# A change to a kernel

A Trainium2 kernel in Tile. Each change is traced through the code before it is run; then its result is given, and at the end why.

## The inputs

From the reference program:

~~~python
D_MODEL = 1024
BATCH = 1
SEQ = 512
DEPTH = 2
N_EVEN = (DEPTH + 1) // 2
N_ODD = DEPTH // 2
EPS = 1e-6
GLA_HEADS = 4
GLA_DK = 64
GLA_DV = 128
GLA_RANK = 16
GLA_TAU = 16.0
GLA_CHUNK = 64
GLA_QK = GLA_HEADS * GLA_DK
GLA_V = GLA_HEADS * GLA_DV
SWA_HEADS = 8
SWA_KV_HEADS = 2
SWA_HEAD_DIM = 64
SWA_GROUP = SWA_HEADS // SWA_KV_HEADS
WINDOW = 128
SWA_BLOCK = 128
SWA_Q = SWA_HEADS * SWA_HEAD_DIM
SWA_KV = SWA_KV_HEADS * SWA_HEAD_DIM
N_BUCKETS = 32
MAX_DISTANCE = 128
IN_SPLITS = (GLA_QK, GLA_QK, GLA_V, GLA_V, GLA_RANK, SWA_Q, SWA_KV, SWA_KV)
IN_COLS = GLA_QK + GLA_QK + GLA_V + GLA_V + GLA_RANK + SWA_Q + SWA_KV + SWA_KV
MIX_OUT = GLA_V + SWA_Q
POOL_WINDOWS = (2, 4, 8, 16)
POOL_GROUP = D_MODEL // 4
D_FF = 4 * D_MODEL
kernel_name = "hybrid_gla_swa_pool_adaln"
_drawn_inputs = setup_inputs
def setup_inputs(seed: int = 0) -> dict:
    key = jax.random.key(seed)
    ks = jax.random.split(key, 17)
    f32 = jnp.float32
    nrm = lambda k, s: jax.random.normal(k, s, f32)
    return {
        "x": nrm(ks[0], (BATCH, SEQ, D_MODEL)),
        "c": nrm(ks[1], (BATCH, D_MODEL)),
        "norm_w": 1.0 + 0.05 * nrm(ks[2], (DEPTH, 2, D_MODEL)),
        "ada_w": nrm(ks[3], (DEPTH, 2, D_MODEL, 3 * D_MODEL)) * (0.5 * D_MODEL ** -0.5),
        "ada_b": 0.01 * nrm(ks[4], (DEPTH, 2, 3 * D_MODEL)),
        "attn_w_in": nrm(ks[5], (N_EVEN, D_MODEL, IN_COLS)) * D_MODEL ** -0.5,
        "gla_w_gate": nrm(ks[6], (N_EVEN, GLA_RANK, GLA_QK)) * GLA_RANK ** -0.5,
        "gla_b_gate": 0.1 * nrm(ks[7], (N_EVEN, GLA_QK)),
        "gla_norm_w": 1.0 + 0.05 * nrm(ks[8], (N_EVEN, GLA_DV)),
        "attn_sinks": 0.5 * nrm(ks[9], (N_EVEN, SWA_HEADS)),
        "attn_w_out": nrm(ks[10], (N_EVEN, MIX_OUT, D_MODEL)) * MIX_OUT ** -0.5,
        "rel_bias": 0.5 * nrm(ks[11], (N_BUCKETS, SWA_HEADS)),
        "pool_w": nrm(ks[12], (N_ODD, 4, POOL_GROUP, POOL_GROUP)) * POOL_GROUP ** -0.5,
        "pool_scale": 1.0 + 0.1 * nrm(ks[13], (N_ODD, D_MODEL)),
        "mlp_w1": nrm(ks[14], (DEPTH, D_MODEL, D_FF)) * D_MODEL ** -0.5,
        "mlp_w2": nrm(ks[15], (DEPTH, D_FF, D_MODEL)) * D_FF ** -0.5,
        "final_norm_w": 1.0 + 0.05 * nrm(ks[16], (D_MODEL,)),
    }
def setup_inputs(seed=0):
    import zlib
    import numpy as np
    out = dict(_drawn_inputs(seed))
    spreads = {}
    factors = {'gla_b_gate': 7.136,
     'gla_norm_w': 7.063,
     'attn_sinks': 8.0,
     'rel_bias': 2.931,
     'pool_scale': 3.237}
    for name, (base, spread) in spreads.items():
        noise = np.random.default_rng([zlib.crc32(name.encode()), seed]).standard_normal(out[name].shape)
        drawn = base * np.exp(spread * noise) if base else spread * noise
        out[name] = __import__('jax').numpy.asarray(drawn.astype(out[name].dtype))
    for name, factor in factors.items():
        out[name] = (out[name] * factor).astype(out[name].dtype)
    return out
~~~

## The kernel

This version passes the check below. Parts that the changes do not touch are left out, as marked.

~~~python
import math
from contextlib import ExitStack
import numpy as np
import concourse.bass as bass
import concourse.tile as tile
from concourse import mybir
from concourse.masks import make_identity
from concourse._compat import with_exitstack
F32 = mybir.dt.float32
F32R = mybir.dt.float32r
I32 = mybir.dt.int32
AF = mybir.ActivationFunctionType
ALU = mybir.AluOpType
AX = mybir.AxisListType
P = 128
T = 512
D = 1024
ND = D // P
NT = T // P
FF = 4096
FC = 512
NFC = FF // FC
EPS = 1e-6
LR = 384
RAW = 1024
HALF = T // 2
# ... lines 27 to 43 left out
def _bands():
    bands = np.zeros((P, 4, HALF), np.float32)
# ... lines 46 to 54 left out
class _InOrder:
    def __init__(self, tc, engine):
        self.tc, self.engine = tc, engine
# ... lines 58 to 61 left out
def trunk(ctx: ExitStack, tc: tile.TileContext, ins, out):
    nc = tc.nc
    V, S, G, TE = nc.vector, nc.scalar, nc.gpsimd, nc.tensor
    PSUM = bass.MemoryType.PSUM
    const = ctx.enter_context(tc.tile_pool(name="const", bufs=1))
    xpool = ctx.enter_context(tc.tile_pool(name="xpool", bufs=1))
    h_a = ctx.enter_context(tc.tile_pool(name="h_a", bufs=1))
    wraw = ctx.enter_context(tc.tile_pool(name="wraw", bufs=4))
    wsplit = ctx.enter_context(tc.tile_pool(name="wsplit", bufs=4))
# ... lines 71 to 73 left out
    ps_tp = ctx.enter_context(tc.tile_pool(name="ps_tp", bufs=1, space=PSUM))
# ... lines 75 to 77 left out
    def nm(s):
        uid[0] += 1
        return f"{s}_{uid[0]}"
    def mm_ps():
        return ps_mm.tile([P, 512], F32, tag="mm", name=nm("mm"))
    def sc_ps():
        return ps_sc.tile([P, 512], F32, tag="sc", name=nm("sc"))
    def tp_ps():
        return ps_tp.tile([P, 512], F32, tag="tp", name=nm("tp"))
    def po_ps():
        return ps_po.tile([P, 512], F32, tag="po", name=nm("po"))
    def ad_ps():
        return ps_ad.tile([P, 512], F32, tag="ad", name=nm("ad"))
    def wk(tag, shape, dt=F32, bufs=None):
        kw = {} if bufs is None else {"bufs": bufs}
        return work.tile(list(shape), dt, tag=tag, name=nm(tag), **kw)
    HALVES = (slice(0, HALF), slice(HALF, T))
    Q = _InOrder(tc, nc.sync)
    c_sb = const.tile([P, ND], F32, name="c_sb")
    Q.dma_start(c_sb, ins["c"][0].rearrange("(p k) -> p k", p=P))
    first = ExitStack()
    fpool = first.enter_context(tc.tile_pool(name="first", bufs=1))
    big = lambda name: fpool.tile([P, D], F32, tag="big", name=nm(name), bufs=14)
    wv00 = ins["ada_w"][0, 0].rearrange("(p k) n -> p k n", p=P)
    def ada_loads(j0, nj):
        w = nj * P
        kt_ = 1024 // (2 * w)
        tiles = []
        for k0 in range(0, ND, kt_):
            rv = big("adaw").rearrange("p (s k n) -> p s k n", s=2, k=kt_)
            for s in range(2):
                c0 = 1024 * s + j0 * P
                Q.dma_start(rv[:, s], wv00[:, k0 : k0 + kt_, c0 : c0 + w])
            tiles.append(rv)
        return tiles
    ada_first = ada_loads(0, 1)
    xin = [big("xin") for tb in range(NT)]
    for tb in range(NT):
        Q.dma_start(xin[tb], ins["x"][0, P * tb : P * tb + P, :])
    ident = const.tile([P, P], F32, name="ident")
    make_identity(nc, ident)
    rows = wk("acc", (P, T))
    rows_b, rows_v = rows[:, 0:P], rows[0:11, P : 2 * P]
    nc.scalar.dma_start(rows_b[0:96], ins["ada_b"].rearrange("l s (j p) -> (l s j) p", p=P))
    nc.scalar.dma_start(rows_b[96:P], ins["norm_w"].rearrange("l s (j p) -> (l s j) p", p=P))
    G.dma_start(rows_v[0:8], ins["pool_scale"].rearrange("l (j p) -> (l j) p", p=P))
    G.dma_start(rows_v[8:9], ins["gla_norm_w"])
    G.dma_start(rows_v[9:11], ins["gla_b_gate"].rearrange("l (j p) -> (l j) p", p=P))
    inv_d = const.tile([P, P], F32, name="inv_d")
    G.memset(inv_d, 1.0 / D)
    inv_v = const.tile([P, P], F32, name="inv_v")
    G.memset(inv_v, 1.0 / P)
    one_col = const.tile([P, 63], F32, name="one_col")
    G.memset(one_col, 0.0)
    G.memset(one_col[:, 31:32], 1.0)
    eps = const.tile([P, 1], F32, name="eps")
    G.memset(eps, EPS)
    S.preload_act_table_set("natural_log_exp_and_others")
    sc = const.tile([P, ND], F32, name="sc")
    ec = const.tile([P, ND], F32, name="ec")
    S.activation(ec, c_sb, AF.Exp, scale=-1.0)
    V.tensor_scalar(ec, ec, 1.0, None, op0=ALU.add)
    V.reciprocal(ec, ec)
    V.tensor_tensor(sc, c_sb, ec, op=ALU.mult)
    cols_b = const.tile([P, 96], F32, name="cols_b")
    cols_n = const.tile([P, 32], F32, name="cols_n")
    tp = tp_ps()[:, 0:P]
    TE.transpose(tp, rows_b, ident)
    S.copy(cols_b, tp[:, 0:96])
    V.tensor_scalar(cols_n, tp[:, 96:P], -0.5, None, op0=ALU.mult)
    cols_v = const.tile([P, 11], F32, name="cols_v")
    tp = po_ps()
    TE.transpose(tp[:, 0:11], rows_v, ident[0:11, 0:11])
    S.copy(cols_v, tp[:, 0:11])
    V.tensor_scalar(cols_v[:, 8:9], cols_v[:, 8:9], -0.5, None, op0=ALU.mult)
    gnw = cols_v[:, 8:9]
    bgate = lambda j: cols_v[:, 9 + j : 10 + j]
    x = [xpool.tile([P, T], F32, name=f"x{j}") for j in range(ND)]
    sqsum = {}
    def add_square(j, hf, n_, fast=False):
        new, xj = (lambda: wk("acc", (P, T))[:, 0:HALF]) if fast else (lambda: wk("sq", (P, HALF))), x[j][:, HALVES[hf]]
        if n_ == 0:
            sqsum[hf] = [wk("sqsum", (P, HALF))]
        elif n_ == 1 and fast:
            sqsum[hf].append(pp.tile([P, HALF], F32, tag="sqsum2", name=nm("sqsum2")))
        i = n_ % len(sqsum[hf])
        if n_ < len(sqsum[hf]) and (n_ == 0 or fast):
            S.activation(sqsum[hf][i], xj, AF.Square)
        else:
            sq = new()
            S.activation(sq, xj, AF.Square)
            e = V if i == 1 or n_ == ND - 1 else G
            e.tensor_tensor(sqsum[hf][i], sqsum[hf][i], sq, op=ALU.add)
        if n_ == ND - 1 and fast:
            V.tensor_tensor(sqsum[hf][0], sqsum[hf][0], sqsum[hf][1], op=ALU.add)
    def rsqrt2(ms, y0, u):
        S.activation(y0, ms, AF.Ln, bias=eps)
        S.activation(y0, y0, AF.Exp, scale=-0.5)
        S.activation(u, y0, AF.Square)
# ... lines 177 to 186 stand in the diff
            mods[l, s] = (const.tile([P, 24], F32, name=f"mod{l}{s}"), const.tile([P, ND], F32, name=f"amul{l}{s}"))
    ada_rows = const.tile([P, P], F32, name="ada_rows")
    G.memset(ada_rows, 0.0)
    def ada_sum(accs, m_view, b_view, n):
        ada_bias(ada_cross(accs, n), m_view, b_view)
    def ada_bias(ps, m_view, b_view):
        if len(m_view.shape) == 3:
            ps = ps.rearrange("p (s j) -> p s j", s=2)
        V.tensor_tensor(m_view, ps, b_view, op=ALU.add)
    def ada_cross(accs, n):
        ps = ad_ps()[:, 0:n]
        for j in range(n):
            for i, acc in enumerate(accs):
                TE.matmul(ps[:, j : j + 1], acc(j), one_col[:, 31:32], start=i == 0, stop=i == len(accs) - 1)
        return ps
    def ada_acc(acc, rv, sk, first):
        if first:
            V.tensor_scalar(acc, rv, sk, None, op0=ALU.mult)
        else:
            V.scalar_tensor_tensor(acc, rv, sk, acc, op0=ALU.mult, op1=ALU.add)
    def ada_cols(l, s, c0, share=1):
        mod, am = mods[l, s]
        acc = wk("acc", (P, T))
        wv = ins["ada_w"][l, s].rearrange("(p k) n -> p k n", p=P)
        for k0 in range(0, ND, 2):
            rt = wraw.tile([P, RAW], F32, tag="raw", name=nm("adaw"))
            rv = rt.rearrange("p (k n) -> p k n", k=2)
            nc.sync.dma_start(rv, wv[:, k0 : k0 + 2, c0 : c0 + 512])
            if k0 < ND - 2 * share:
                for k in range(2):
                    ada_acc(acc, rv[:, k], sc[:, k0 + k : k0 + k + 1], k0 + k == 0)
            else:
                for k in range(2):
                    S.mul(rv[:, k], rv[:, k], sc[:, k0 + k : k0 + k + 1])
                G.tensor_tensor(rv[:, 0], rv[:, 0], rv[:, 1], op=ALU.add)
                G.tensor_tensor(acc, acc, rv[:, 0], op=ALU.add)
        n_, o = c0 // 512, 8 * (2 * l + s)
        r = o + n_
        ps = ad_ps()[:, 0:P]
        for j in range(4):
            TE.matmul(ps[32 * j : 32 * j + 32], one_col[:, 31 - r : 63 - r], acc[:, j * P : (j + 1) * P],
                      start=True, stop=True)
        V.tensor_tensor(ada_rows, ada_rows, ps, op=ALU.add)
        if n_ == 5 or n_ == 3 and l == 0:
            n0 = 4 if l == 0 and n_ == 5 else 0
            ps = ad_ps()[:, 0 : 4 * (n_ + 1 - n0)]
            TE.matmul(ps, ada_rows, ident.rearrange("p (j c) -> p c j", c=32)[:, o + n0 : r + 1], start=True, stop=True)
            b0 = (l * 2 + s) * 24
            V.tensor_tensor(mod[:, 4 * n0 : 4 * n_ + 4], ps, cols_b[:, b0 + 4 * n0 : b0 + 4 * n_ + 4], op=ALU.add)
            if n0 == 0:
                b0 = (l * 2 + s) * 8
                V.scalar_tensor_tensor(am, mod[:, 8:16], 1.0, cols_n[:, b0 : b0 + 8], op0=ALU.add, op1=ALU.mult)
# ... lines 239 to 252 stand in the diff
        n = a * b
        rt = wraw.tile([P, RAW], F32, tag="raw", name=nm("w"))
        if parts == 1:
            nc.sync.dma_start(rt[:, :n].rearrange("p (a b) -> p a b", a=a), src)
        else:
            dst = rt[:, :n].rearrange("p (a c b) -> p a c b", a=a, c=parts)
            for i in range(parts):
                nc.sync.dma_start(dst[:, :, i], src[:, :, i])
        pool = wsplit
        if spare:
            turn[0] += 1
            if turn[0] % 6 >= 4:
                pool = spare[0]
        th = pool.tile([P, RAW], F32R, tag="wh", name=nm("wh"))
        tl = pool.tile([P, RAW], F32R, tag="wl", name=nm("wl"))
        S.copy(th[:, :n], rt[:, :n])
        lo.tensor_tensor(tl[:, :n], rt[:, :n], th[:, :n].bitcast(F32), op=ALU.subtract)
        return (
            th[:, :n].rearrange("p (a b) -> p a b", a=a),
            tl[:, :n].rearrange("p (a b) -> p a b", a=a),
        )
    def mm3(ps, wh, wl, ah, al, start, stop):
        TE.matmul(ps, wh, ah, start=start, stop=False)
        TE.matmul(ps, wh, al, start=False, stop=False)
        TE.matmul(ps, wl, ah, start=False, stop=stop)
    def x_update(j, ps, g, ts=slice(0, T)):
        V.scalar_tensor_tensor(x[j][:, ts], ps, g, x[j][:, ts], op0=ALU.mult, op1=ALU.add)
    def down_halves(tiles, ah, al, g, ks, between, squares=True):
        for hf, ts in enumerate(HALVES):
            for j in range(ND):
                ps = mm_ps()[:, 0:HALF]
                cs = slice(j % 2 * P, (j % 2 + 1) * P)
                wh, wl = tiles[j // 2]
                for i in range(ks):
                    mm3(ps, wh[:, i, cs], wl[:, i, cs], ah(i)[:, ts], al(i)[:, ts], i == 0, i == ks - 1)
                x_update(j, ps, g[:, j : j + 1], ts)
                if squares:
                    add_square(j, hf, j)
                else:
                    between(hf, j)
            if squares:
                between(hf)
    w_in = ins["attn_w_in"][0].rearrange("(k p) n -> p k n", p=P)
    late = ExitStack()
    mod00, am00 = mods[0, 0]
    hh, hl = new_h(h_a)
    V, S, G, TE = [_InOrder(tc, e) for e in (V, S, G, TE)]
    def w_loads(j0, nj):
        tiles = []
        for j in range(j0, j0 + nj):
            rt = big("w")
            Q.dma_start(rt[:, 0:768], w_in[:, j, 1552:2320])
            tiles.append(rt)
        return tiles
    def w_hi(raws):
        his = []
        for rt in raws:
            th = wsplit.tile([P, RAW], F32R, tag="wh", name=nm("wh"))
            S.copy(th[:, 0:768], rt[:, 0:768])
            his.append(th)
        return his
    def w_lo(raws, his):
        los = []
        for rt, th in zip(raws, his):
            tl = wsplit.tile([P, RAW], F32R, tag="wl", name=nm("wl"))
            G.tensor_tensor(tl[:, 0:768], rt[:, 0:768], th[:, 0:768].bitcast(F32), op=ALU.subtract)
            los.append(tl)
        return los
    def ada_on_dve(rvs, ks, acc, first):
        kt_ = ND // len(rvs)
        for k in ks:
            ada_acc(acc, rvs[k // kt_][:, :, k % kt_], sc[:, k : k + 1], first and k == ks[0])
    def ada_on_act(rvs, acc):
        for k in range(2):
            S.mul(rvs[0][:, :, k], rvs[0][:, :, k], sc[:, k : k + 1])
        G.tensor_tensor(acc, rvs[0][:, :, 0], rvs[0][:, :, 1], op=ALU.add)
    def ada_psum(nj, acc):
        return ada_cross([lambda j: acc[:, j // nj, j % nj * P : (j % nj + 1) * P]], 2 * nj)
    def ada_mod(j0, nj, ps):
        some = lambda t: t.rearrange("p (s j) -> p s j", s=2)[:, :, j0 : j0 + nj]
        ada_bias(ps, some(mod00[:, 0:16]), some(cols_b[:, 0:16]))
        js = slice(j0, j0 + nj)
        V.scalar_tensor_tensor(am00[:, js], mod00[:, 8 + j0 : 8 + j0 + nj], 1.0, cols_n[:, js],
                               op0=ALU.add, op1=ALU.mult)
    new_acc = lambda nj: wk("acc", (P, T))[:, : 2 * nj * P].rearrange("p (s n) -> p s n", s=2)
    acc = new_acc(1)
    ada_on_dve(ada_first, range(ND), acc, True)
# ... lines 340 to 342 left out
    rs00 = sc_ps()
    tps = [f() for f in (sc_ps, tp_ps, po_ps, mm_ps, mm_ps, mm_ps)]
    def x_in(tb, js):
        for j in js:
            TE.transpose(tps[j][:, tb * P : (tb + 1) * P], xin[tb][:, j * P : (j + 1) * P], ident)
    def rs_bcast(tb):
        TE.matmul(rs00[:, tb * P : (tb + 1) * P], ss[:, tb : tb + 1].broadcast_to([P, P]), ident, start=True, stop=True)
    def x_copy(j, e):
        e(x[j], tps[j])
    def rms_of(t0, t1, between=None):
        s_, y_ = ss[:, t0:t1], sy[:, t0:t1]
        V.tensor_scalar(s_, s_, 1.0 / D, EPS, op0=ALU.mult, op1=ALU.add)
        S.activation(y_, s_, AF.Ln)
        S.activation(y_, y_, AF.Exp, scale=-0.5)
        if between:
            between()
        V.tensor_tensor(s_, s_, y_, op=ALU.mult)
        V.tensor_tensor(s_, s_, y_, op=ALU.mult)
        V.scalar_tensor_tensor(s_, s_, 3.0, y_, op0=ALU.subtract, op1=ALU.mult)
    for tb in range(NT):
# ... lines 363 to 365 left out
        S.activation(sqx, xin[tb], AF.Square, accum_out=ss[:, tb : tb + 1])
# ... lines 367 to 369 left out
    for tb in range(NT):
# ... lines 371 to 375 left out
    def x_scaled(j):
        xr[j] = fpool.tile([P, T], F32, tag="xr", name=nm("xr"), bufs=4)
        V.tensor_tensor(xr[j], x[j], rs00, op=ALU.mult)
    def h_parts(j):
        S.activation(hh[j], xr[j], AF.Identity, bias=mod00[:, j : j + 1], scale=am00[:, j : j + 1])
        S.activation(xr[j], xr[j], AF.Identity, bias=mod00[:, j : j + 1], scale=am00[:, j : j + 1])
    def h_lo(j):
        G.tensor_tensor(hl[j], xr[j], hh[j].bitcast(F32), op=ALU.subtract)
# ... lines 384 to 391 left out
    def qkv(i, k_):
        j0, nj = stages[i]
        his, los = parts[i]
        for j in range(j0, j0 + nj):
            w, a = ((his, hh), (los, hh), (his, hl))[k_]
            for c in range(6):
                TE.matmul(qkv_ps[c], w[j - j0][:, c * P : (c + 1) * P], a[j], start=j == 0 and k_ == 0,
                          stop=j == ND - 1 and k_ == 2)
# ... lines 400 to 409 left out
        for tb in range(NT):
# ... lines 411 to 414 left out
    for i, (j0, nj) in enumerate(stages):
        js = range(j0, j0 + nj)
# ... lines 417 to 452 left out
    V, S, G, TE = nc.vector, nc.scalar, nc.gpsimd, nc.tensor
    first.close()
    with ExitStack() as st:
        gp_ = st.enter_context(tc.tile_pool(name="gla", bufs=1))
        gw = st.enter_context(tc.tile_pool(name="gla_w", bufs=2))
        swa_stack = ExitStack()
        sp = swa_stack.enter_context(tc.tile_pool(name="swa", bufs=1, side="right"))
# ... lines 460 to 475 left out
        G.affine_select(out=caus, in_=caus, compare_op=ALU.is_ge, fill=0.0, base=0,
                        pattern=[[0, 2], [1, P]], channel_multiplier=-1)
# ... lines 478 to 484 left out
        bias = [sp.tile([P, 4, 256], F32, name=f"bias{i}") for i in range(2)]
# ... lines 486 to 509 left out
        tp = tp_ps()
        for tb in range(NT):
# ... lines 512 to 515 left out
        def swa(n, kv):
            lo = 0 if n else 128
# ... lines 518 to 557 left out
        def proj(tiles, c0, m=P):
            ps = mm_ps()
            for k in range(ND):
                wh, wl, kk = tiles[k]
                mm3(ps[0:m], wh[:, kk, c0 : c0 + m], wl[:, kk, c0 : c0 + m], hh[k], hl[k], k == 0, k == ND - 1)
            return ps
        def load_cols(c0, n, per):
            by = []
            for k0 in range(0, ND, per):
                wh, wl = load_w(w_in[:, k0 : k0 + per, c0 : c0 + n], per, n, lo=G)
                by += [(wh, wl, i) for i in range(per)]
            return by
        def load_w_pair(i):
            by = []
            for k0 in (0, 4):
                src = w_in[:, k0 : k0 + 4, 0:512].rearrange("p k (b n) -> p k b n", b=2)
                wh, wl = load_w(src[:, :, :, i * P : (i + 1) * P], 4, 256, 2, lo=G)
# ... lines 575 to 583 left out
        def gates():
# ... lines 585 to 588 left out
            for i in range(2):
# ... lines 590 to 598 left out
                for c in range(8):
                    cs = slice(64 * c, 64 * c + 64)
# ... lines 601 to 613 left out
        def k_end(i):
            e = gw.tile([P, T], F32, tag="ga", name=nm("ke"))
            V.tensor_tensor(e.rearrange("p (n c) -> p n c", c=64), kt[i].rearrange("p (n c) -> p n c", c=64),
                            dec[i].unsqueeze(2).broadcast_to([P, 8, 64]), op=ALU.mult)
            tp = mm_ps()
            for tb in range(NT):
                TE.transpose(tp[:, tb * P : (tb + 1) * P], e[:, tb * P : (tb + 1) * P], ident)
            S.copy(kn[:, :, i * P : (i + 1) * P], tp.rearrange("p (a b) -> p a b", a=NT))
        def v_block(half, tbs):
            if tbs[0] == 0:
                wt["v"] = load_cols(512 + 256 * half, 256, 4)
            ps2 = mm_ps()
            for n_, tb in enumerate(tbs):
                ps = ps2[:, 256 * n_ : 256 * n_ + 256]
                for k in range(ND):
                    wh, wl, kk = wt["v"][k]
                    ah, al = hh[k][:, tb * P : (tb + 1) * P], hl[k][:, tb * P : (tb + 1) * P]
                    TE.matmul(ps, ah, wh[:, kk], start=k == 0, stop=False)
                    TE.matmul(ps, ah, wl[:, kk], start=False, stop=False)
                    TE.matmul(ps, al, wh[:, kk], start=False, stop=k == ND - 1)
# ... lines 634 to 659 left out
        h_b = ctx.enter_context(tc.tile_pool(name="h_b", bufs=1, side="right"))
# ... lines 661 to 667 left out
        oh, ol = new_h(h_a)
        carry = [None]
        def gla_intra(tb):
            ts_ = slice(tb * P, (tb + 1) * P)
            aT = lw.tile([P, 4, P], F32, tag="aT", name=nm("aT"))
            G.memset(aT, 0.0)
            for o in range(2):
                ps = sc_ps().rearrange("p (h i) -> p h i", h=4)
                for i in range(2):
                    TE.matmul(ps[:, i], kt[i][rows2[o], ts_], qt[i][rows2[o], ts_], start=True, stop=True)
                V.copy_predicated(aT[:, 2 * o : 2 * o + 2], caus.bitcast(I32), ps[:, 0:2])
            return aT
        def gla_state(tb):
            state = carry[0]
            states = [state]
            for cc in range(2):
# ... lines 684 to 687 left out
                pd = tp_ps()
                for h in range(4):
                    TE.matmul(pd[rows2[h % 2], (h // 2) * P : (h // 2 + 1) * P],
                                     kn[tk, tb, h * 64 : h * 64 + 64], gv[tb][tk, h * P : (h + 1) * P],
                                     start=True, stop=True)
                new = gw.tile([P, 256], F32, tag="state", name=nm("state"), bufs=4)
                if state is None:
                    V.tensor_copy(new, pd[:, 0:256])
                else:
                    for i in range(2):
                        V.scalar_tensor_tensor(new[:, i * P : (i + 1) * P], state[:, i * P : (i + 1) * P],
                                               dec[i][:, c : c + 1], pd[:, i * P : (i + 1) * P],
                                               op0=ALU.mult, op1=ALU.add)
                state = new
                states.append(state)
            carry[0] = state
            return [(cc, states[cc]) for cc in range(2) if states[cc] is not None]
        def gla_out(tb, aT, inter):
            ts_ = slice(tb * P, (tb + 1) * P)
            on = lw.tile([P, T], F32, tag="on", name=nm("on"))
            sq = gw.tile([P, T], F32, tag="ga", name=nm("osq"))
            for o in range(2):
                po = po_ps()[:, 0:256]
                for i in range(2):
                    h = 2 * i + o
                    TE.matmul(po[:, i * P : (i + 1) * P], gv[tb][:, h * P : (h + 1) * P], aT[:, 2 * o + i],
                                     start=True, stop=not inter)
                    for n_, (cc, s_) in enumerate(inter):
                        TE.matmul(po[:, i * P + 64 * cc : i * P + 64 * cc + 64],
                                         s_[rows2[o], i * P : (i + 1) * P],
                                         qt[i][rows2[o], tb * P + 64 * cc : tb * P + 64 * cc + 64],
                                         start=False, stop=n_ == len(inter) - 1)
                cs = slice(256 * o, 256 * o + 256)
                S.activation(sq[:, cs], po, AF.Square)
                S.mul(on[:, cs], po, gnw)
            pm = sc_ps()
            TE.matmul(pm, inv_v, sq, start=True, stop=True)
            rs = rsqrt2(pm, gw.tile([P, T], F32, tag="gm", name=nm("gy")), gw.tile([P, T], F32, tag="ga", name=nm("gu")))
            V.tensor_tensor(on, on, rs, op=ALU.mult)
            on4 = on.rearrange("p (h t) -> p h t", h=4)
            V.tensor_tensor(on4, on4, gg[:, :, ts_], op=ALU.mult)
            for o in range(2):
                for i in range(2):
                    h, cs = 2 * i + o, slice((2 * o + i) * P, (2 * o + i + 1) * P)
                    S.copy(oh[h][:, ts_], on[:, cs])
                    V.tensor_tensor(ol[h][:, ts_], on[:, cs], oh[h][:, ts_].bitcast(F32), op=ALU.subtract)
        w_out = ins["attn_w_out"][0].rearrange("(k p) n -> p k n", p=P)
        def swa_out(jp):
            wh, wl = load_w(w_out[:, 4:8, jp * 256 : jp * 256 + 256], 4, 256, lo=G)
            for j in (2 * jp, 2 * jp + 1):
                ps = mm_ps()
                cs = slice(j % 2 * P, (j % 2 + 1) * P)
                for i in range(4):
                    mm3(ps, wh[:, i, cs], wl[:, i, cs], oh[4 + i], ol[4 + i], i == 0, i == 3)
                x_update(j, ps, mod00[:, 16 + j : 17 + j])
# ... lines 743 to 746 left out
        for i in range(4):
            S.copy(oh[4 + i], osw[i])
            G.tensor_tensor(ol[4 + i], osw[i], oh[4 + i].bitcast(F32), op=ALU.subtract)
        for tb in range(NT):
            nxt = (gla_intra(tb + 1), gla_state(tb + 1)) if tb + 1 < NT else None
            with tc.issue_after(log_exp.ins):
                gla_out(tb, aT, inter)
            if nxt:
                aT, inter = nxt
            swa_out(tb)
            ada_cols(0, 1, 1024 + 512 * tb)
        tiles = [load_w(w_out[:, 0:4, jp * 256 : jp * 256 + 256], 4, 256) for jp in range(4)]
        h = new_h(h_b)
        def h_half(hf):
            rs = rstd(hf)
            for j in range(ND):
                make_h(0, 1, h, j, HALVES[hf], rs)
        down_halves(tiles, lambda i: oh[i], lambda i: ol[i], mod00[:, 16:24], 4, h_half)
# ... lines 765 to 864 stand in the diff
        if c <= 6:
            ada_cols(1, 0, 512 * (c - 1))
            ada_cols(1, 1, 512 * (c - 1))
    pool_stack = ExitStack()
    pp = pool_stack.enter_context(tc.tile_pool(name="poolm", bufs=1))
    gs = const.tile([P, ND], F32, name="gs")
    mod10, am10 = mods[1, 0]
    band_h = pp.tile([P, 4, HALF], F32R, name="band_h")
    first_h = pp.tile([P, 4, PAD], F32R, name="first_h")
    first_l = pp.tile([P, 4, PAD], F32R, name="first_l")
# ... lines 875 to 882 stand in the diff
        rt = wraw.tile([P, RAW], F32, tag="raw", name=nm("band"))
        rv = rt.rearrange("p (g n) -> p g n", g=4)
        nc.sync.dma_start(rv, ins["bands"])
        S.copy(band_h, rv)
        rt = wraw.tile([P, RAW], F32, tag="raw", name=nm("band"))
        rv = rt[:, 0 : 4 * PAD].rearrange("p (g n) -> p g n", g=4)
        nc.sync.dma_start(rv, ins["band_starts"])
        S.copy(first_h, rv)
        V.tensor_tensor(first_l, rv, first_h.bitcast(F32), op=ALU.subtract)
        V.tensor_tensor(gs, mod10[:, 16:24], cols_v[:, 0:8], op=ALU.mult)
        S.copy(shift_h, mod10[:, 0:8])
        V.tensor_tensor(shift_l, mod10[:, 0:8], shift_h.bitcast(F32), op=ALU.subtract)
        pw = ins["pool_w"][0].rearrange("g (k p) n -> p (g k) n", p=P)
        for g in range(4):
            if g % 2 == 0:
                rt = wraw.tile([P, RAW], F32, tag="raw", name=nm("pw"))
                nc.sync.dma_start(rt.rearrange("p (a b) -> p a b", a=4), pw[:, 2 * g : 2 * g + 4])
                ps = sc_ps()
            rv = rt[:, g % 2 * T : (g % 2 + 1) * T]
            wh, wl = h_tile(4 + g, True, "pwh"), h_tile(4 + g, False, "pwl")
            S.copy(wh, rv)
            V.tensor_tensor(wl, rv, wh.bitcast(F32), op=ALU.subtract)
            o = ps[:, g % 2 * 256 : (g % 2 + 1) * 256]
            for k in range(2):
                j = 2 * g + k
                pw_h[j], pw_l[j] = [t_[:, 256 * k : 256 * k + 256] for t_ in (wh, wl)]
                for i, (sh, w) in enumerate(((shift_h, pw_h), (shift_h, pw_l), (shift_l, pw_h))):
# ... lines 910 to 946 stand in the diff
        if hf:
            for u in (u_h, u_l):
                mms.append((ps[:, 0:PAD], u[b0 - 1, g][:, cs], band_h[:, g, P : P + PAD]))
        else:
            for u, r in ((u_h, first_h), (u_h, first_l), (u_l, first_h)):
                mms.append((ps[:, 0:PAD], u[0, g][:, cs], r[:, g]))
        for u in (u_h, u_l):
# ... lines 954 to 978 stand in the diff
    ss = fp.tile([P, 24], F32, name="ss", bufs=1)
    outs = {}
    def finish(hf, j):
        for tb in (2 * hf, 2 * hf + 1):
            if j % 4 == 0:
                outs[tb, j // 4] = sc_ps() if j < 4 else (tp_ps if tb % 2 else po_ps)()
            TE.transpose(outs[tb, j // 4][:, j % 4 * P : (j % 4 + 1) * P], x[j][:, tb * P : (tb + 1) * P], ident)
            if j in (3, 6, 7):
                c, c0, c1 = {3: (0, 0, 512), 6: (1, 0, 384), 7: (2, 384, 512)}[j]
                S.activation(wk("acc", (P, T))[:, c0:c1], outs[tb, j // 4][:, c0:c1], AF.Square,
                             accum_out=ss[:, 4 * tb + c : 4 * tb + c + 1])
            if j == ND - 1:
                r, y = ss[:, 16 + tb : 17 + tb], ss[:, 20 + tb : 21 + tb]
                V.reduce_sum(r, ss[:, 4 * tb : 4 * tb + 3], axis=AX.X)
                V.tensor_scalar(r, r, 1.0 / D, EPS, op0=ALU.mult, op1=ALU.add)
                S.activation(y, r, AF.Ln)
                S.activation(y, y, AF.Exp, scale=-0.5)
                V.scalar_tensor_tensor(r, r, y, y, op0=ALU.mult, op1=ALU.mult)
                V.tensor_scalar(r, r, -0.5, 1.5, op0=ALU.mult, op1=ALU.add)
                V.tensor_tensor(r, r, y, op=ALU.mult)
                o = wraw.tile([P, RAW], F32, tag="raw", name=nm("o"))
                for q in range(2):
# ... lines 1001 to 1007 stand in the diff
    import concourse.bacc as bacc
    from concourse.bass_utils import run_bass_kernel_spmd
    nc = bacc.Bacc("TRN2", target_bir_lowering=False, num_devices=1)
    given = {name: np.ascontiguousarray(inputs[name]) for name in _INS}
    given["bucket_rows"] = _bucket_rows()
    given["bands"], given["band_starts"] = _bands()
    arrays, aps = {}, {}
    for name, a in given.items():
        arrays[f"in_{name}"] = a
        aps[name] = nc.dram_tensor(f"in_{name}", a.shape, mybir.dt.from_np(a.dtype), kind="ExternalInput").ap()
# ... lines 1018 to 1022 left out
~~~

## The check

Each version is built for the chip and then run in the instruction-level simulator with its race detector on. The run must end, and the outputs must be finite and agree with the reference within bounds. A version can fail by a data race, a semaphore race, a deadlock, NaN or inf, wrong values, a read of memory that it has not written, or a refusal by the build. The simulator fills memory that was never written with NaN and refuses most reads of bytes that still belong to an earlier tile. Tile gives a tile its slot at its first write; tiles of one tag take their slots in the order in which the code first writes them, while other ready work may be reordered; a deadlock over slots is found when the kernel is built.

## Change 1, to the kernel above

~~~diff
--- before.py
+++ after.py
@@ -177,10 +177,14 @@
         V.scalar_tensor_tensor(u, ms, EPS, u, op0=ALU.add, op1=ALU.mult)
         V.scalar_tensor_tensor(u, u, 3.0, y0, op0=ALU.subtract, op1=ALU.mult)
         return u
-    def rstd(hf):
-        ps = ad_ps()[:, 0:HALF]
-        TE.matmul(ps, inv_d, sqsum[hf][0], start=True, stop=True)
-        return rsqrt2(ps, wk("rs_y", (P, HALF)), wk("rs_u", (P, HALF)))
+    def rstd(hf, cols=HALF):
+        ps = ad_ps()[:, 0:cols]
+        if cols == HALF:
+            TE.matmul(ps, inv_d, sqsum[hf][0], start=True, stop=True)
+        else:
+            for b in range(cols):
+                TE.matmul(ps[:, b : b + 1], sqsum[hf][0][:, b * P : (b + 1) * P], inv_d[:, 0:1], start=True, stop=True)
+        return rsqrt2(ps, wk("rs_y", (P, HALF))[:, 0:cols], wk("rs_u", (P, HALF))[:, 0:cols])
     mods = {}
     for l in range(2):
         for s in range(2):
@@ -239,14 +243,19 @@
     def new_h(pool):
         return ([pool.tile([P, T], F32R, tag=f"hh{j}", name=nm("hh")) for j in range(ND)],
                 [pool.tile([P, T], F32R, tag=f"hl{j}", name=nm("hl")) for j in range(ND)])
-    def make_h(l, s, h, j, ts, rs):
+    def make_h(l, s, h, j, ts, rs, mix=False):
         mod, am = mods[l, s]
-        hh, hl = h
         t = wk("ht", (P, HALF))
-        V.scalar_tensor_tensor(t, x[j][:, ts], am[:, j : j + 1], rs, op0=ALU.mult, op1=ALU.mult)
-        S.activation(hh[j][:, ts], t, AF.Identity, bias=mod[:, j : j + 1])
-        V.scalar_tensor_tensor(hl[j][:, ts], t, mod[:, j : j + 1], hh[j][:, ts].bitcast(F32),
-                               op0=ALU.add, op1=ALU.subtract)
+        hj, lj, shift, scale = h[0][j][:, ts], h[1][j][:, ts], mod[:, j : j + 1], am[:, j : j + 1]
+        if mix and j % 2:
+            V.tensor_tensor(t, x[j][:, ts], rs, op=ALU.mult)
+            S.activation(hj, t, AF.Identity, bias=shift, scale=scale)
+            S.activation(t, t, AF.Identity, bias=shift, scale=scale)
+            G.tensor_tensor(lj, t, hj.bitcast(F32), op=ALU.subtract)
+        else:
+            V.scalar_tensor_tensor(t, x[j][:, ts], scale, rs, op0=ALU.mult, op1=ALU.mult)
+            S.activation(hj, t, AF.Identity, bias=shift)
+            V.scalar_tensor_tensor(lj, t, shift, hj.bitcast(F32), op0=ALU.add, op1=ALU.subtract)
     spare = []
     turn = [0]
     def load_w(src, a, b, parts=1, lo=V):
@@ -765,100 +774,74 @@
         late.close()
     gp = ctx.enter_context(tc.tile_pool(name="mlp", bufs=2))
     spare.append(ctx.enter_context(tc.tile_pool(name="wsplit2", bufs=2)))
-    def mlp(l, h, after, filler, squares=True):
-        hh, hl = h
-        gate = mods[l, 1][0][:, 16:24]
-        w1 = ins["mlp_w1"][l].rearrange("(k p) f -> p k f", p=P)
-        w2 = ins["mlp_w2"][l].rearrange("(f p) d -> p f d", p=P)
-        def act(gh, gl, f, ts, ps):
+    class Mlp:
+        def __init__(self, l, h):
+            self.h, self.gate = h, mods[l, 1][0][:, 16:24]
+            self.w1 = ins["mlp_w1"][l].rearrange("(k p) f -> p k f", p=P)
+            self.w2 = ins["mlp_w2"][l].rearrange("(f p) d -> p f d", p=P)
+        def new_g(self):
+            return (gp.tile([P, 4, T], F32R, tag="gh", name=nm("gh")), gp.tile([P, 4, T], F32R, tag="gl", name=nm("gl")))
+        def act(self, g, f, ts, ps):
+            gh, gl = g
             r = gp.tile([P, T], F32, tag="r", name=nm("r"))[:, 0 : ts.stop - ts.start]
             S.activation(r, ps, AF.Relu)
             S.activation(gh[:, f, ts], r, AF.Square)
             V.tensor_tensor(r, r, r, op=ALU.mult)
             V.tensor_tensor(gl[:, f, ts], r, gh[:, f, ts].bitcast(F32), op=ALU.subtract)
-        def new_g():
-            return (gp.tile([P, 4, T], F32R, tag="gh", name=nm("gh")), gp.tile([P, 4, T], F32R, tag="gl", name=nm("gl")))
-        def up_first():
-            gs = [new_g(), new_g()]
-            tiles = {(fp, k0): load_w(w1[:, k0 : k0 + 4, 256 * fp : 256 * fp + 256], 4, 256, lo=V)
-                     for fp in range(3) for k0 in (0, 4)}
-            def mm_up(ps, f, k, ts):
-                wh, wl = tiles[f // 2, k // 4 * 4]
-                cs = slice(f % 2 * P, (f % 2 + 1) * P)
-                mm3(ps, wh[:, k % 4, cs], wl[:, k % 4, cs], hh[k][:, ts], hl[k][:, ts], k == 0, k == ND - 1)
-            for ts in HALVES:
-                new = (tp_ps, po_ps) if l == 0 else (mm_ps, mm_ps)
-                banks = [e() for e in new]
-                view = lambda f: banks[f % 2][:, f // 2 % 2 * HALF : (f // 2 % 2 + 1) * HALF]
+        def load_first(self, lo):
+            self.gs = [self.new_g(), self.new_g()]
+            self.first = {(fp, k0): load_w(self.w1[:, k0 : k0 + 4, 256 * fp : 256 * fp + 256], 4, 256, lo=lo)
+                          for fp in range(3) for k0 in (0, 4)}
+        def up_part(self, ps, f, k, ts):
+            (hh, hl), (wh, wl) = self.h, self.first[f // 2, k // 4 * 4]
+            cs = slice(f % 2 * P, (f % 2 + 1) * P)
+            mm3(ps, wh[:, k % 4, cs], wl[:, k % 4, cs], hh[k][:, ts], hl[k][:, ts], k == 0, k == ND - 1)
+        def up_half(self, hf, wide, banks):
+            ts = HALVES[hf]
+            for fs in [range(wide)] + [[f] for f in range(wide, 6)]:
+                pss = [banks()[:, 0:HALF] for f in fs]
                 for k in range(ND):
-                    for f in range(2):
-                        mm_up(view(f), f, k, ts)
-                for f in range(2):
-                    act(*gs[0], f, ts, view(f))
-                for f in range(2, 6):
-                    if f == 4 or f == 5 and l == 0:
-                        banks[f % 2] = new[f % 2]()
-                    elif f == 5:
-                        view = lambda f: banks[0][:, HALF:T]
-                    for k in range(ND):
-                        mm_up(view(f), f, k, ts)
-                    act(*gs[f // 4], f % 4, ts, view(f))
-            return gs
-        def up(c, g=None):
-            gh, gl = g or new_g()
-            for f in range(2 if g else 0, 4):
+                    for ps, f in zip(pss, fs):
+                        self.up_part(ps, f, k, ts)
+                for ps, f in zip(pss, fs):
+                    self.act(self.gs[f // 4], f % 4, ts, ps)
+        def up(self, c, g=None):
+            hh, hl = self.h
+            f0 = 2 if g else 0
+            g = g or self.new_g()
+            for f in range(f0, 4):
                 if f % 2 == 0:
                     by = []
                     for k0 in (0, 4):
                         c0 = c * FC + f * P
-                        wh, wl = load_w(w1[:, k0 : k0 + 4, c0 : c0 + 256], 4, 256)
+                        wh, wl = load_w(self.w1[:, k0 : k0 + 4, c0 : c0 + 256], 4, 256)
                         by += [(wh, wl, i) for i in range(4)]
                 ps = mm_ps()
                 cs = slice(f % 2 * P, (f % 2 + 1) * P)
                 for k in range(ND):
                     wh, wl, kk = by[k]
                     mm3(ps, wh[:, kk, cs], wl[:, kk, cs], hh[k], hl[k], k == 0, k == ND - 1)
-                act(gh, gl, f, slice(0, T), ps)
-            return gh, gl
-        def down(c, gh, gl):
+                self.act(g, f, slice(0, T), ps)
+            return g
+        def down(self, c, g):
+            gh, gl = g
             for j in range(ND):
                 if j % 2 == 0:
-                    wh, wl = load_w(w2[:, 4 * c : 4 * c + 4, j * P : j * P + 256], 4, 256)
+                    wh, wl = load_w(self.w2[:, 4 * c : 4 * c + 4, j * P : j * P + 256], 4, 256)
                 ps = mm_ps()
                 cs = slice(j % 2 * P, (j % 2 + 1) * P)
                 for f in range(4):
                     mm3(ps, wh[:, f, cs], wl[:, f, cs], gh[:, f], gl[:, f], f == 0, f == 3)
-                x_update(j, ps, gate[:, j : j + 1])
-        def down_last(gs):
-            tiles = {}
-            for hf, js in enumerate((range(ND), (2, 3, 4, 5, 6, 7, 0, 1))):
-                ts = HALVES[hf]
-                for n_, j in enumerate(js):
-                    if hf == 0 or j < 2:
-                        tiles[j] = load_w(w2[:, 24:32, j * P : (j + 1) * P], 8, P, lo=G)
-                    wh, wl = tiles[j]
-                    ps = mm_ps()[:, 0:HALF]
-                    for f in range(8):
-                        gh, gl = gs[f // 4]
-                        mm3(ps, wh[:, f], wl[:, f], gh[:, f % 4, ts], gl[:, f % 4, ts], f == 0, f == 7)
-                    x_update(j, ps, gate[:, j : j + 1], ts)
-                    add_square(j, hf, n_)
-                    after[0](hf, j)
-                after[1](hf)
-        prev, g1 = up_first()
-        for c in range(1, NFC):
-            g = up(c, g1 if c == 1 else None)
-            if c < NFC - 1 or not squares:
-                down(c - 1, *prev)
-            filler(c)
-            gs, prev = (prev, g), g
-        if squares:
-            down_last(gs)
-            return
-        c = NFC - 1
-        tiles = [load_w(w2[:, 4 * c : 4 * c + 4, jp * 256 : jp * 256 + 256], 4, 256) for jp in range(4)]
-        gh, gl = prev
-        down_halves(tiles, lambda i: gh[:, i], lambda i: gl[:, i], gate, 4, after, squares)
+                x_update(j, ps, self.gate[:, j : j + 1])
+        def middle(self, last, filler):
+            gs = self.gs
+            for c in range(1, NFC):
+                g = self.up(c, gs[1] if c == 1 else None)
+                if c > 1:
+                    gs.append(g)
+                if c - 1 < last:
+                    self.down(c - 1, gs[c - 1])
+                filler(c)
     def filler0(c):
         if c == 7:
             pool_load()
@@ -875,8 +858,11 @@
     shift_w = pp.tile([P, 4, 256], F32, name="shift_w")
     shift_h = pp.tile([P, ND], F32R, name="shift_h")
     shift_l = pp.tile([P, ND], F32R, name="shift_l")
-    pw_h, pw_l, u_h, u_l, u_ps, h1 = {}, {}, {}, {}, {}, []
-    bank4 = lambda g: (sc_ps, sc_ps, tp_ps, po_ps)[g]()
+    pw_h, pw_l, u_h, u_l, u_parts, u_ps = {}, {}, {}, {}, {}, {}
+    four = [0]
+    def bank4():
+        four[0] += 1
+        return (sc_ps, sc_ps, tp_ps, po_ps)[(four[0] - 1) % 4]()
     def h_tile(i, hi, name):
         return h_a.tile([P, T], F32R, tag=f"{'hh' if hi else 'hl'}{i}", name=nm(name))
     def pool_load():
@@ -910,37 +896,35 @@
                     TE.matmul(o, sh[:, j : j + 1].broadcast_to([P, P]), w[j], start=k + i == 0, stop=k + i == 3)
             if g % 2:
                 S.copy(shift_w[:, g - 1 : g + 1].rearrange("p g n -> p (g n)"), ps)
-    def pool_in(hf, j):
-        if not h1:
-            h1.append(new_h(h_b))
-        ts, g, am = HALVES[hf], j // 2, am10[:, j : j + 1]
-        part = lambda lo, j_: h1[0][lo][j_][:, HALVES[1]]
-        S.mul(part(0, j), x[j][:, ts], am)
-        V.scalar_tensor_tensor(part(1, j), x[j][:, ts], am, part(0, j).bitcast(F32), op0=ALU.mult, op1=ALU.subtract)
-        if j % 2 == 0:
-            return
-        ps = u_ps[hf, g] = bank4(g if hf == 0 else (g - 1) % 4)
+    part = lambda lo, j: h1[lo][j][:, HALVES[1]]
+    def pool_a(hf, j):
+        V.scalar_tensor_tensor(part(1, j), x[j][:, HALVES[hf]], am10[:, j : j + 1], part(0, j).bitcast(F32),
+                               op0=ALU.mult, op1=ALU.subtract)
+    def pool_in(hf, g):
+        ps = u_ps[hf, g] = bank4()
         for b in range(2):
             tb, o = slice(b * P, (b + 1) * P), ps[:, 256 * b : 256 * b + 256]
-            for j_ in (j - 1, j):
-                a_h, a_l = part(0, j_)[:, tb], part(1, j_)[:, tb]
-                TE.matmul(o, a_h, pw_h[j_], start=j_ < j, stop=False)
-                TE.matmul(o, a_h, pw_l[j_], start=False, stop=False)
-                TE.matmul(o, a_l, pw_h[j_], start=False, stop=j_ == j)
-    def pool_scale_u(hf, g, rs):
-        ps = u_ps[hf, g]
+            for j in (2 * g, 2 * g + 1):
+                a_h, a_l = part(0, j)[:, tb], part(1, j)[:, tb]
+                TE.matmul(o, a_h, pw_h[j], start=j % 2 == 0, stop=False)
+                TE.matmul(o, a_h, pw_l[j], start=False, stop=False)
+                TE.matmul(o, a_l, pw_h[j], start=False, stop=j % 2 == 1)
+    def pool_scale_u(hf, g):
+        ps, rs = u_ps[hf, g], rs_u[hf]
         th, tl = h_tile(4 * hf + g, True, "uh"), h_tile(4 * hf + g, False, "ul")
         for b in range(2):
             o = ps[:, 256 * b : 256 * b + 256]
             V.scalar_tensor_tensor(o, o, rs[:, b : b + 1], shift_w[:, g], op0=ALU.mult, op1=ALU.add)
+            u_h[2 * hf + b, g], u_l[2 * hf + b, g] = [t_[:, 256 * b : 256 * b + 256] for t_ in (th, tl)]
         S.copy(th, ps)
-        V.tensor_tensor(tl, ps, th.bitcast(F32), op=ALU.subtract)
-        for b in range(2):
-            u_h[2 * hf + b, g], u_l[2 * hf + b, g] = [t_[:, 256 * b : 256 * b + 256] for t_ in (th, tl)]
-    def pool_out(hf, n, ps):
+        u_parts[hf, g] = th, tl
+    def pool_lo_u(hf, g):
+        th, tl = u_parts[hf, g]
+        V.tensor_tensor(tl, u_ps[hf, g], th.bitcast(F32), op=ALU.subtract)
+    def pool_out(hf, n):
         g, b0 = n // 2, 2 * hf
         cs = slice(n % 2 * P, (n % 2 + 1) * P)
-        ps = ps[:, n % 2 * HALF : (n % 2 + 1) * HALF]
+        ps = out_ps[hf, n] = bank4()[:, 0:HALF]
         mms = []
         for u in (u_h, u_l):
             mms.append((ps, u[b0, g][:, cs], band_h[:, g]))
@@ -954,25 +938,72 @@
             mms.append((ps[:, P:HALF], u[b0 + 1, g][:, cs], band_h[:, g, 0:P]))
         for i, (o, lhs, rhs) in enumerate(mms):
             TE.matmul(o, lhs, rhs, start=i == 0, stop=i == len(mms) - 1)
-        x_update(n, ps, gs[:, n : n + 1], HALVES[hf])
-    def pool_mix(hf):
-        gr = (0, 1, 2, 3) if hf == 0 else (1, 2, 3, 0)
-        ps = ad_ps()[:, 0:2]
-        for b in range(2):
-            TE.matmul(ps[:, b : b + 1], sqsum[hf][0][:, b * P : (b + 1) * P], inv_d[:, 0:1], start=True, stop=True)
-        rs = rsqrt2(ps, wk("rs_y", (P, HALF))[:, 0:2], wk("rs_u", (P, HALF))[:, 0:2])
-        for g in gr:
-            pool_scale_u(hf, g, rs)
-        for i, g in enumerate(gr):
-            ps = bank4(i)
-            for n in (2 * g, 2 * g + 1):
-                pool_out(hf, n, ps)
-                add_square(n, hf, 2 * i + n % 2, True)
-        rs = rstd(hf)
-        for j in range(ND):
-            make_h(1, 1, h1[0], j, HALVES[hf], rs)
-    mlp(0, h, (pool_in, pool_mix), filler0)
+    mlp0 = Mlp(0, h)
+    mlp0.load_first(V)
+    alternate = [0]
+    def tp_po():
+        alternate[0] += 1
+        return (po_ps, tp_ps)[alternate[0] % 2]()
+    for hf in range(2):
+        mlp0.up_half(hf, 2, tp_po)
+    mlp0.middle(6, filler0)
+    h1 = new_h(h_b)
+    mlp1 = Mlp(1, h1)
+    out_ps, rs_u, rs_h, down_ps, up_ps, counts = {}, {}, {}, {}, {}, {}
+    turn[0] = -1
+    tiles, again = [[load_w(mlp0.w2[:, 24:32, j * P : (j + 1) * P], 8, P, lo=G) for j in js] for js in (range(ND), range(2))]
+    mlp1.load_first(G)
+    def nth(*key):
+        counts[key] = counts.get(key, -1) + 1
+        return counts[key]
+    def s_down(hf, j, part):
+        ts, (wh, wl) = HALVES[hf], (again if hf and j < 2 else tiles)[j]
+        if part != "b":
+            down_ps[hf, j] = mm_ps()[:, 0:HALF]
+        for f in {"": range(8), "a": range(4), "b": range(4, 8)}[part]:
+            gh, gl = mlp0.gs[6 + f // 4]
+            mm3(down_ps[hf, j], wh[:, f], wl[:, f], gh[:, f % 4, ts], gl[:, f % 4, ts], f == 0, f == 7)
+    def s_x(hf, j, _):
+        x_update(j, down_ps[hf, j], mlp0.gate[:, j : j + 1], HALVES[hf])
+        add_square(j, hf, nth("x", hf))
+        S.mul(part(0, j), x[j][:, HALVES[hf]], am10[:, j : j + 1])
+    def s_y(hf, n, _):
+        x_update(n, out_ps[hf, n], gs[:, n : n + 1], HALVES[hf])
+        add_square(n, hf, nth("y", hf), True)
+    def s_r(hf, *_):
+        rs_u[hf] = rstd(hf, 2)
+    def s_R(hf, *_):
+        rs_h[hf] = rstd(hf)
+    def s_f(hf, f, part):
+        if part != "b":
+            up_ps[hf, f] = mm_ps()[:, 0:HALF]
+        for k in {"": range(8), "a": range(4), "b": range(4, 8)}[part]:
+            mlp1.up_part(up_ps[hf, f], f, k, HALVES[hf])
+    steps = {
+        "d": s_down, "x": s_x, "y": s_y, "r": s_r, "R": s_R, "f": s_f,
+        "a": lambda hf, j, _: pool_a(hf, j),
+        "u": lambda hf, g, _: pool_in(hf, g),
+        "s": lambda hf, g, _: pool_scale_u(hf, g),
+        "t": lambda hf, g, _: pool_lo_u(hf, g),
+        "b": lambda hf, n, _: pool_out(hf, n),
+        "h": lambda hf, j, _: make_h(1, 1, h1, j, HALVES[hf], rs_h[hf], True),
+        "g": lambda hf, f, _: mlp1.act(mlp1.gs[f // 4], f % 4, HALVES[hf], up_ps[hf, f]),
+    }
+    E = mybir.EngineType
+    with tc.manual_schedule(engines={E.PE, E.DVE, E.Activation}):
+        for step in ("dA0 xA0 aA0 dA1 xA1 aA1 dA2 xA2 aA2 uA0 dA3 xA3 aA3 dA4 xA4 aA4 uA1 dA5 xA5 aA5 dA6 xA6 aA6 uA2 "
+            "dA7 xA7 aA7 dB2 rA uA3 "
+            "sA0 sA1 tA0 dB3 xB2 sA2 tA1 bA0 sA3 tA2 yA0 aB2 dB4a tA3 "
+            "bA2 bA1 xB3 yA2 yA1 dB4b aB3 bA4 bA3 yA4 yA3 dB5a xB4 bA6 bA5 yA6 yA5 aB4 dB5b bA7 yA7 uB1 "
+            "xB5 dB6 RA aB5 dB7 xB6 aB6 hA0 hA1 hA2 uB2 dB0 xB7 aB7 hA3 hA4 hA5 uB3 dB1 xB0 aB0 hA6 hA7 "
+            "xB1 aB1 fA0 rB uB0 fA1 gA0 "
+            "sB1 sB2 tB1 bB2 sB3 tB2 yB2 fA2a gA1 "
+            "bB4 sB0 tB3 yB4 bB3 yB3 fA2b tB0 bB6 bB5 yB6 yB5 fA3a gA2 bB0 bB7 yB0 yB7 fA3b bB1 yB1 "
+            "fA4 gA3 RB fA5 gA4 hB0 hB1 hB2 hB3 gA5 hB4 hB5 hB6 hB7 "
+        ).split():
+            steps[step[0]]("AB".index(step[1]), int(step[2:3] or 0), step[3:])
     pool_stack.close()
+    mlp1.up_half(1, 3, mm_ps)
     fp = ctx.enter_context(tc.tile_pool(name="fin", bufs=2))
     fwb = fp.tile([P, D], F32, name="fwb", bufs=1)
     nc.sync.dma_start(fwb, ins["final_norm_w"].partition_broadcast(P))
@@ -1001,7 +1032,10 @@
                     qs = slice(q * T, (q + 1) * T)
                     V.scalar_tensor_tensor(o[:, qs], outs[tb, q], r, fwb[:, qs], op0=ALU.mult, op1=ALU.mult)
                     nc.sync.dma_start(out[0, tb * P : (tb + 1) * P, qs], o[:, qs])
-    mlp(1, h1[0], finish, lambda c: None, squares=False)
+    mlp1.middle(7, lambda c: None)
+    tiles = [load_w(mlp1.w2[:, 28:32, jp * 256 : jp * 256 + 256], 4, 256) for jp in range(4)]
+    gh, gl = mlp1.gs[7]
+    down_halves(tiles, lambda i: gh[:, i], lambda i: gl[:, i], mlp1.gate, 4, finish, False)
 _INS = ["x", "c", "norm_w", "ada_w", "ada_b", "attn_w_in", "gla_w_gate", "gla_b_gate", "gla_norm_w",
         "attn_sinks", "attn_w_out", "rel_bias", "pool_w", "pool_scale", "mlp_w1", "mlp_w2", "final_norm_w"]
 def kernel(**inputs):
~~~

### Trace

1. Hunks in order.
- `rstd(hf, cols=HALF)`: adds a 2-column form, one `ad` bank, tags `rs_y`/`rs_u`.
- `make_h(..., mix=False)`: odd j may take `tensor_tensor`, two ACT Identities and a `G` subtract; tag `ht`.
- `Mlp` class replaces `mlp`: tags `gh`/`gl`/`r`, `wh`/`wl`, banks tp/po/mm.
- `bank4()`: counter over sc, sc, tp, po.
- `pool_in`, `pool_a`, `pool_scale_u`, `pool_lo_u`, `pool_out`: split, with one bank per `pool_out` output.
- A step string run under `tc.manual_schedule` for PE, DVE and Activation; `turn[0] = -1`; loads moved ahead of it.
- Tail: `mlp1.middle(7, ...)` and `down_halves`.

2. `rstd` with `cols=2`. The two one-column matmuls give the sums for 128 tokens each, as the removed `pool_mix` lines did. Each is a closed group, so the second's `start` clearing the bank's bits loses nothing (the Trainium skill, PSUM page: bits are cleared, not data). `rsqrt2` receives views of equal width.

3. `make_h` mix. `am` carries -0.5 and `rs` carries -2. For odd j, t = x·rs, then scale·t+shift goes to `hj` in F32R and to `t` in F32, and `G` subtracts. Same value as the even path. The `G` operands `t`, `hj`, `lj` are all SBUF, so the no-PSUM rule for GpSimd holds. The in-place second Identity follows the first one's read on the same engine.

4. `Mlp` for layer 0. `up_half(hf, 2, tp_po)`: `alternate` goes to 1, giving tp, then po; f=2..5 take tp, po, tp, po. Each bank is read by `act` before its next allocation. `middle(6)`: c=1 passes `gs[1]` with f0=2; c=2 appends `gs[2]` after `down(0)` has freed a slot; at c=7 `down(5)` is already written, so `gs[7]` takes that slot and `gs[6]`, `gs[7]` stay live. `s_down` reads `w2[:, 24:32]` and `gs[6 + f // 4]`: chunks 6 and 7, exactly those left out by `c - 1 < last`.

5. Weight slots. `wsplit` has 4 and `wsplit2` has 2. With `turn` starting at -1, loads 0..15 have turn%6 = 0,1,2,3,4,5,0,1,2,3,4,5,0,1,2,3. Tiles t4, t5 and loads 10, 11 go to the spare pool. In `wsplit`: t0..t3, t6, t7, again0, again1, 12..15. Is anything needed before its slot is free? t6 and t7 follow dA0 and dA1, since half B uses `again` for j<2. again0 and again1 follow dB2 and dB3. Loads 10, 11 follow dB4b and dB5b. Loads 12, 13 follow dB6, dB7; 14, 15 follow dB0, dB1. fA0 comes after dB1, so the supply order has no cycle. The `S.copy` of these loads stands before the block; it must run interleaved with the block's ACT work. How `manual_schedule` treats outside instructions is not printed and is not judged here.

6. mm banks. `tps` with `rs00` asks for at least 2 sc and 3 mm banks at once; with one each of tp, po, ad that is all 8, hence exactly 2 and 3. Order: dB2, dB3, xB2, dB4a, xB3, dB4b, dB5a, xB4: at most two live. Last: fA4, gA3, fA5, gA4, gA5: two live. `mlp1.up_half(1, 3, mm_ps)` takes three when all are free.

7. `bank4` by count. uA0..uA3 are 1-4 (sc, sc, tp, po). bA0 is 5, reusing sc after tA0. bA2 is 6 (after tA1), bA1 is 7 tp (after tA2), bA4 is 8 po (after tA3), bA3 is 9 (after yA0), bA6 is 10 (after yA2), bA5 is 11 (after yA1), bA7 is 12 (after yA4). uB1 is 13 (after yA3), uB2 14 (yA6), uB3 15 (yA5), uB0 16 (yA7). bB2 is 17 (tB1), bB4 18 (tB2), bB3 19 (tB3), bB6 20 (tB0), bB5 21 (yB2), bB0 22 (yB4), bB7 23 (yB3), bB1 24 (yB6). Every release is written before the reuse, so in-order PE, DVE and ACT cannot wait on themselves.

8. Data order in the string. uA0 follows aA1; uA3 follows aA7; uB1 follows aB3; uB2 follows aB5; uB3 follows aB7; uB0 follows aB1. rA follows xA7; rB follows xB1, the eighth xB. bA6 follows tA3; bB6 follows tB3; bB0 follows tB0; bB2 reads `u[1, g]` from half A, alive in tags hh0..3. RA and RB follow eight y's each. hA7 precedes fA0. `u_l` is bound at s but first read by b, after t writes it.

9. Shared bytes. `part` is columns 256:512 of `h1`; hA writes columns 0:256, and hB writes 256:512 after uB0, the last reader. xB2 overwrites part 2 after uA1. Half B's `uh` takes tags hh4..7, holding `pw_h`/`pw_l`: sB1 follows uB1, sB2 uB2, sB3 uB3, sB0 uB0. `h1` takes h_b slots after layer 0's last `up`. No stale or unwritten read appears.

10. Is `sqsum` safe? Tiles are first written at xA0, xB2, yA0, yB2. The second lives until rB while the third is needed at yA0: two slots are required, since rB comes far later and ACT is in order. With one slot this would be a cycle. The `work` pool's count is in left-out lines, so this stays open rather than a finding. With two, yA0 takes the slot freed by rA, and yB2 that of RA or rB. `sqsum2` (one slot) is done with at yA7 before yB4 needs it. `rs_u` tiles are strictly sequential: sA3 before RA, hA7 before rB, sB0 before RB.

11. gA0 first writes a `gh` slot after dB1, the last read of `mlp0.gs`. `pool_out` starts with a full 256-column write in its own bank, then adds partial columns; correct accumulation. `nth` yields 0..7 for each key, matching the `ND - 1` branches. Parsing: `rA` gives index 0 and an empty part; `dB4a` gives "a", and "b" keeps the bank.

12. Tail. `middle(7)` runs downs 0..6, and `down_halves` takes rows 28:32 with `gs[7]`; four consecutive loads use at most 4 `wsplit` and 2 spare slots. `tiles` is rebound only after the block's closures have run. No new tag is created, so space is unchanged.

13. Weighing: data order, banks and weight slots all close. The riskiest new access is the `wh` slot turnover, closed by the order dB2 through dB1 ahead of fA0; the open point is the hidden `sqsum` count and the interleaving of loads, either of which would show as a deadlock. The forecast is a pass.

Verdict before the run: it passes the check (chance of passing: 80 in 100).

### Result

The version passed the check.

## Why change 1 passed

A near version deadlocked:

~~~text
DeadlockException: Deadlock detected!
Tile wh_1088_6731 (needed by I-6733, InstTensorCopy from kernel.py::277) is waiting for a slot of tag 'wh' of pool 'wsplit' (bufs=4); all of that tag's slots are held by wh_930_5387, wh_933_5393, wh_936_5399, wh_945_5417.
Tile w_1107_6869 (needed by I-6870, InstDMACopy from kernel.py::265) is waiting for a slot of tag 'raw' of pool 'wraw' (bufs=4); all of that tag's slots are held by w_1087_6729, w_1090_6735, w_1097_6801, w_1102_6835.
Tile wh_1103_6837 (needed by I-6839, InstTensorCopy from kernel.py::277) is waiting for a slot of tag 'wh' of pool 'wsplit2' (bufs=2); all of that tag's slots are held by wh_939_5405, wh_942_5411.
[cut]
~~~

From that version to this one:

~~~diff
--- before.py
+++ after.py
@@ -951,4 +951,5 @@
     mlp1 = Mlp(1, h1)
     out_ps, rs_u, rs_h, down_ps, up_ps, counts = {}, {}, {}, {}, {}, {}
+    turn[0] = -1
     tiles, again = [[load_w(mlp0.w2[:, 24:32, j * P : (j + 1) * P], 8, P, lo=G) for j in js] for js in (range(ND), range(2))]
     mlp1.load_first(G)
@@ -998,5 +999,5 @@
             "xB1 aB1 fA0 rB uB0 fA1 gA0 "
             "sB1 sB2 tB1 bB2 sB3 tB2 yB2 fA2a gA1 "
-            "bB4 bB3 sB0 yB4 yB3 tB3 fA2b tB0 bB6 bB5 yB6 yB5 fA3a gA2 bB0 bB7 yB0 yB7 fA3b bB1 yB1 "
+            "bB4 sB0 tB3 yB4 bB3 yB3 fA2b tB0 bB6 bB5 yB6 yB5 fA3a gA2 bB0 bB7 yB0 yB7 fA3b bB1 yB1 "
             "fA4 gA3 RB fA5 gA4 hB0 hB1 hB2 hB3 gA5 hB4 hB5 hB6 hB7 "
         ).split():
~~~

The version holds because each PSUM bank handed out by `bank4` is released earlier in the step string than its next use. The place that decides is in half B. By count, `uB3` is call 15 and `bB3` is call 19; both index `tp_ps`, whose pool has `bufs=1`. The last reader of the `uB3` bank is `tB3` (`pool_lo_u`), on DVE. The string has `bB4 sB0 tB3 yB4 bB3 yB3`, and `tB3` needs only earlier work.

The near version had `bB4 bB3 sB0 yB4 yB3 tB3`. There `bB3` waits for `tB3`, `tB3` stands behind `yB3` on DVE, and `yB3` needs `bB3`: a cycle.

The printed message names `wh` and `raw`, not `tp`, and is cut. The held `wh_930` to `wh_945` are the six loads of `mlp1.load_first`. The waiting loads belong to `mlp1.middle`, so every earlier load already had its slot. The `wh` lines are therefore likely a consequence of the `tp` cycle.

The other differing line, `turn[0] = -1`, only shifts which loads use `wsplit2`: 56 earlier loads leave `turn` at 2 modulo 6. It likely did not decide the case; not run alone. The deciding rule is one order per engine plus a slot freed only after its last reader. The second half follows from how slots are assigned; that `tc.manual_schedule` keeps the written order on each listed engine is inferred, since its code is not printed.

On a chip. No chip run of this version is shown, and a pass in the simulator leaves that open.

The trace in hindsight. Step 7 decided it: its count gives "bB3 19 (tB3)", the exact wait that the near version closed into a cycle, and it checks that the release is written before the reuse.



Step 13 put the weight slots first; in the near version those waits are likely only the visible consequence, and the deciding place was the bank in step 7.

Two doubts were left open on unprinted matter: the `sqsum` buffer count in step 10, and how loads outside the block interleave with `manual_schedule` in step 5. The pass shows that neither deadlocks in this build. Step 6 derived the bank counts from printed uses, since most of the PSUM pool lines are left out.

To carry over. When a hand-written step order shares rotating PSUM banks, number the bank calls and check that the last reader of each bank stands before the next user, and before anything on that reader's engine that depends on that user. Slot waits that a deadlock message lists may be consequences of a cycle in another tag.
